# A change to a kernel

A Trainium2 kernel in Tile for eight cores. Each change is traced through the code before it is run; then its result is given, and at the end why.

## The reference

~~~python
import jax, jax.numpy as jnp
from jax import lax
import numpy as np
D_MODEL = 1024
BATCH = 1
SEQ = 1024
DEPTH = 1
D_MIX = D_MODEL
SB_HEADS = 8
SB_HEAD_DIM = 64
D_SB = SB_HEADS * SB_HEAD_DIM
D_RG = D_MIX - D_SB
RG_BLOCKS = 8
RG_BLOCK_DIM = D_RG // RG_BLOCKS
CONV_WIDTH = 4
RG_C = 8.0
D_IN_PROJ = 3 * D_SB + 2 * D_RG
Q_BLOCK = 128
PEER_HEADS = 8
PEER_N_KEYS = 128
PEER_N_EXPERTS = PEER_N_KEYS * PEER_N_KEYS
PEER_D_KEY = 256
PEER_HALF = PEER_D_KEY // 2
PEER_TOPK = 16
TOKEN_CHUNK = 128
EPS = 1e-6
kernel_name = "hymba_stickbreak_rglru_peer"
def rms_norm(x, g):
    xf = x.astype(jnp.float32)
    y = xf * lax.rsqrt(jnp.mean(xf * xf, axis=-1, keepdims=True) + EPS)
    return (y * g.astype(jnp.float32)).astype(x.dtype)
def stick_breaking_attention(q, k, v):
    B, H, S, Dh = q.shape
    nb = S // Q_BLOCK
    scale = Dh ** -0.5
    kpos = jnp.arange(S)
    def block(i):
        q_blk = lax.dynamic_slice_in_dim(q, i * Q_BLOCK, Q_BLOCK, axis=2)
        qpos = i * Q_BLOCK + jnp.arange(Q_BLOCK)
        causal = kpos[None, :] < qpos[:, None]
        z = jnp.einsum('bhqd,bhkd->bhqk', q_blk, k).astype(jnp.float32) * scale
        log_beta = jax.nn.log_sigmoid(z)
        log_one_minus = jnp.where(causal, jax.nn.log_sigmoid(-z), 0.0)
        suffix = lax.cumsum(log_one_minus, axis=3, reverse=True) - log_one_minus
        w = jnp.where(causal, jnp.exp(log_beta + suffix), 0.0)
        return jnp.einsum('bhqk,bhkd->bhqd', w.astype(v.dtype), v)
    out = lax.map(block, jnp.arange(nb))
    return out.transpose(1, 2, 0, 3, 4).reshape(B, H, S, Dh)
def causal_depthwise_conv(x, w, bias):
    S = x.shape[1]
    xp = jnp.pad(x, ((0, 0), (CONV_WIDTH - 1, 0), (0, 0)))
    y = xp[:, 0:S, :] * w[0]
    for j in range(1, CONV_WIDTH):
        y = y + xp[:, j:j + S, :] * w[j]
    return y + bias
def rg_lru(x, w_a, b_a, w_x, b_x, lam):
    B, S, C = x.shape
    xb = x.reshape(B, S, RG_BLOCKS, RG_BLOCK_DIM)
    r = jax.nn.sigmoid(jnp.einsum('bsni,nij->bsnj', xb, w_a).reshape(B, S, C) + b_a)
    i_gate = jax.nn.sigmoid(jnp.einsum('bsni,nij->bsnj', xb, w_x).reshape(B, S, C) + b_x)
    log_a = -RG_C * r.astype(jnp.float32) * jax.nn.softplus(-lam.astype(jnp.float32))
    a = jnp.exp(log_a)
    b = jnp.sqrt(-jnp.expm1(2.0 * log_a)) * (i_gate * x).astype(jnp.float32)
    def step(h, ab):
        a_t, b_t = ab
        h = a_t * h + b_t
        return h, h
    h0 = jnp.zeros((B, C), jnp.float32)
    _, hs = lax.scan(step, h0, (a.transpose(1, 0, 2), b.transpose(1, 0, 2)))
    return hs.transpose(1, 0, 2).astype(x.dtype)
def peer_ffn(x, w_query, sub_keys, expert_u, expert_v):
    B, S, D = x.shape
    T = B * S
    xt = x.reshape(T // TOKEN_CHUNK, TOKEN_CHUNK, D)
    def chunk(xc):
        q = jnp.einsum('td,dhk->thk', xc, w_query)
        q = q.reshape(TOKEN_CHUNK, PEER_HEADS, 2, PEER_HALF)
        s = jnp.einsum('thpk,hpnk->thpn', q, sub_keys).astype(jnp.float32)
        top_s, top_i = lax.top_k(s, PEER_TOPK)
        cand_s = top_s[:, :, 0, :, None] + top_s[:, :, 1, None, :]
        cand_i = top_i[:, :, 0, :, None] * PEER_N_KEYS + top_i[:, :, 1, None, :]
        cand_s = cand_s.reshape(TOKEN_CHUNK, PEER_HEADS, PEER_TOPK * PEER_TOPK)
        cand_i = cand_i.reshape(TOKEN_CHUNK, PEER_HEADS, PEER_TOPK * PEER_TOPK)
        best_s, best_pos = lax.top_k(cand_s, PEER_TOPK)
        idx = jnp.take_along_axis(cand_i, best_pos, axis=-1)
        g = jax.nn.softmax(best_s, axis=-1)
        u = jnp.take(expert_u, idx, axis=0)
        v = jnp.take(expert_v, idx, axis=0)
        act = jax.nn.gelu(jnp.einsum('td,thkd->thk', xc, u))
        return jnp.einsum('thk,thkd->td', (g * act).astype(v.dtype), v)
    y = lax.map(chunk, xt)
    return y.reshape(B, S, D)
def setup_float32(seed: int = 0) -> dict:
    key = jax.random.key(0)
    ks = jax.random.split(key, 24)
    f32 = jnp.float32
    def nrm(k, shape, scale):
        return jax.random.normal(k, shape, f32) * scale
    def gain(k, shape):
        return 1.0 + 0.02 * jax.random.normal(k, shape, f32)
    u_a = jax.random.uniform(ks[11], (DEPTH, D_RG), f32, 0.9, 0.999)
    a_base = u_a ** (1.0 / RG_C)
    rg_lambda = jnp.log(a_base) - jnp.log1p(-a_base)
    return {
        "x": jax.random.normal(ks[0], (BATCH, SEQ, D_MODEL), f32),
        "norm_mix": gain(ks[1], (DEPTH, D_MODEL)),
        "w_in": nrm(ks[2], (DEPTH, D_MODEL, D_IN_PROJ), D_MODEL ** -0.5),
        "q_norm": gain(ks[3], (DEPTH, SB_HEAD_DIM)),
        "k_norm": gain(ks[4], (DEPTH, SB_HEAD_DIM)),
        "conv_w": nrm(ks[5], (DEPTH, CONV_WIDTH, D_RG), CONV_WIDTH ** -0.5),
        "conv_b": nrm(ks[6], (DEPTH, D_RG), 0.01),
        "rg_w_a": nrm(ks[7], (DEPTH, RG_BLOCKS, RG_BLOCK_DIM, RG_BLOCK_DIM), RG_BLOCK_DIM ** -0.5),
        "rg_b_a": nrm(ks[8], (DEPTH, D_RG), 0.01),
        "rg_w_x": nrm(ks[9], (DEPTH, RG_BLOCKS, RG_BLOCK_DIM, RG_BLOCK_DIM), RG_BLOCK_DIM ** -0.5),
        "rg_b_x": nrm(ks[10], (DEPTH, D_RG), 0.01),
        "rg_lambda": rg_lambda,
        "out_norm_sb": gain(ks[12], (DEPTH, D_SB)),
        "out_norm_rg": gain(ks[13], (DEPTH, D_RG)),
        "w_out": nrm(ks[14], (DEPTH, D_MIX, D_MODEL), D_MIX ** -0.5),
        "norm_ffn": gain(ks[15], (DEPTH, D_MODEL)),
        "peer_w_query": nrm(ks[16], (DEPTH, D_MODEL, PEER_HEADS, PEER_D_KEY), D_MODEL ** -0.5),
        "peer_sub_keys": nrm(ks[17], (DEPTH, PEER_HEADS, 2, PEER_N_KEYS, PEER_HALF), PEER_HALF ** -0.5),
        "peer_u": nrm(ks[18], (DEPTH, PEER_N_EXPERTS, D_MODEL), D_MODEL ** -0.5),
        "peer_v": nrm(ks[19], (DEPTH, PEER_N_EXPERTS, D_MODEL), PEER_HEADS ** -0.5),
    }
def reference_float32(x, norm_mix, w_in, q_norm, k_norm, conv_w, conv_b, rg_w_a, rg_b_a,
              rg_w_x, rg_b_x, rg_lambda, out_norm_sb, out_norm_rg, w_out, norm_ffn,
              peer_w_query, peer_sub_keys, peer_u, peer_v):
    B, S, _ = x.shape
    for l in range(DEPTH):
        h = rms_norm(x, norm_mix[l])
        proj = jnp.einsum('bsd,de->bse', h, w_in[l])
        q = proj[:, :, 0:D_SB]
        k = proj[:, :, D_SB:2 * D_SB]
        v = proj[:, :, 2 * D_SB:3 * D_SB]
        x_rg = proj[:, :, 3 * D_SB:3 * D_SB + D_RG]
        g_rg = proj[:, :, 3 * D_SB + D_RG:D_IN_PROJ]
        def to_heads(t):
            return t.reshape(B, S, SB_HEADS, SB_HEAD_DIM).transpose(0, 2, 1, 3)
        qh = rms_norm(to_heads(q), q_norm[l])
        kh = rms_norm(to_heads(k), k_norm[l])
        o_sb = stick_breaking_attention(qh, kh, to_heads(v))
        o_sb = o_sb.transpose(0, 2, 1, 3).reshape(B, S, D_SB)
        x_rg = causal_depthwise_conv(x_rg, conv_w[l], conv_b[l])
        o_rg = rg_lru(x_rg, rg_w_a[l], rg_b_a[l], rg_w_x[l], rg_b_x[l], rg_lambda[l])
        o_rg = o_rg * jax.nn.gelu(g_rg)
        mixed = jnp.concatenate(
            [rms_norm(o_sb, out_norm_sb[l]), rms_norm(o_rg, out_norm_rg[l])], axis=-1)
        x = x + jnp.einsum('bse,ed->bsd', mixed, w_out[l])
        h = rms_norm(x, norm_ffn[l])
        x = x + peer_ffn(h, peer_w_query[l], peer_sub_keys[l], peer_u[l], peer_v[l])
    return x
_drawn_inputs = setup_float32
def setup_float32(seed=0):
    import zlib
    import numpy as np
    out = dict(_drawn_inputs(seed))
    spreads = {}
    factors = {'q_norm': 4.887,
     'k_norm': 5.635,
     'rg_b_a': 24.264,
     'rg_b_x': 8.0,
     'out_norm_sb': 10.563,
     'out_norm_rg': 10.247,
     'norm_ffn': 10.064}
    for name, (base, spread) in spreads.items():
        noise = np.random.default_rng([zlib.crc32(name.encode()), seed]).standard_normal(out[name].shape)
        drawn = base * np.exp(spread * noise) if base else spread * noise
        out[name] = __import__('jax').numpy.asarray(drawn.astype(out[name].dtype))
    for name, factor in factors.items():
        out[name] = (out[name] * factor).astype(out[name].dtype)
    return out
def setup_inputs():
    return {k: jnp.asarray(v).astype(jnp.bfloat16) for k, v in setup_float32(0).items()}
def reference(**inputs):
    out = reference_float32(**{k: v.astype(jnp.float32) for k, v in inputs.items()})
    return jax.tree.map(lambda v: v.astype(jnp.bfloat16), out)
~~~

## The kernel

This version passes the check below. Parts that the changes do not touch are left out, as marked.

~~~python
import concourse.bass as bass
import concourse.tile as tile
from concourse import mybir
from concourse.kernels.custom_comms import mesh
F32 = mybir.dt.float32
BF = mybir.dt.bfloat16
U32 = mybir.dt.uint32
ALU = mybir.AluOpType
ACT = mybir.ActivationFunctionType
AX = mybir.AxisListType
GROUPS = [list(range(8))]
ALL = ("core_a", "core_b", "hbm")
EPS = 1e-6
NEG = -1.0e9
def dbg(name, ap):
    pass
def input_shard_spec():
    return {
        "conv_w": (None, None, ALL),
        "conv_b": (None, ALL),
        "rg_w_a": (None, ALL, None, None),
        "rg_b_a": (None, ALL),
        "rg_w_x": (None, ALL, None, None),
        "rg_b_x": (None, ALL),
        "rg_lambda": (None, ALL),
        "peer_u": (None, ALL, None),
        "peer_v": (None, ALL, None),
    }
def kernel(tc, ins, outs):
    from contextlib import ExitStack
    with ExitStack() as es:
        _body(es, tc, ins, outs)
def _body(es, tc, ins, outs):
    nc = tc.nc
    V, S, G, T = nc.vector, nc.scalar, nc.gpsimd, nc.tensor
    out = outs[0]
    KB = 1024
    big = es.enter_context(tc.tile_pool(name="big", bufs=1))
    sm = es.enter_context(tc.tile_pool(name="sm", bufs=1))
    ps = es.enter_context(tc.tile_pool(name="ps", bufs=7, space=bass.MemoryType.PSUM))
    dr = es.enter_context(tc.tile_pool(name="dr", bufs=1, space=bass.MemoryType.DRAM))
    def bigt(shape, dt, off, name):
        return big.tile(shape, dt, offset=int(off * KB), name=name)
    def psum(shape=(128, 512), dt=F32):
        return ps.tile(list(shape), dt, name="pt", tag="pt")
    def psum1(shape):
        return ps.tile(list(shape), F32, name="po", tag="po", bufs=1)
    def powr(o, i, p):
        S.activation(out=o, in_=i, func=ACT.Ln)
        S.activation(out=o, in_=o, func=ACT.Exp, scale=p)
    pid = nc.sync.partition_id()
    pids = nc.scalar.partition_id()
    ENG = mybir.EngineType
    es.enter_context(tc.manual_schedule(engines={ENG.PE, ENG.Activation, ENG.DVE, ENG.Pool}))
    xT = bigt([128, 8, 1024], BF, 80, "xT")
    UT = [bigt([128, 8, 1024], BF, 16 * c, f"UT{c}") for c in range(2)]
# ... lines 57 to 60 left out
    def wload(q, p, g):
        q.dma_start(out=wdst[:, g], in_=wsrc[:, g, :, bass.ds(p * 64, 64)])
    def xload(k, q=nc.sync):
        q.dma_start_transpose(out=xT[:, k, :], in_=ins["x"][0][:, k * 128:(k + 1) * 128])
    wload(nc.scalar, pids, 0)
    wload(nc.scalar, pids, 1)
    cols = sm.tile([128, 16], BF, name="cols")
    xload(0)
    with nc.allow_non_contiguous_dma(reason="small vectors"):
        nc.sync.dma_start(out=cols[64:128, 0:1], in_=ins["k_norm"][0].rearrange("(p o) -> p o", o=1))
    for k in range(1, 8):
        xload(k)
    wload(nc.sync, pid, 2)
    wo = bigt([128, 8, 1024], BF, 64, "wo")
    nc.sync.dma_start(out=wo[0:64], in_=ins["w_out"][0, 0:512].rearrange("(r p) n -> p r n", p=64))
    nc.sync.dma_start(out=wo[64:128], in_=ins["w_out"][0, 512:1024].rearrange("(r p) n -> p r n", p=64))
    ksrc = ins["peer_sub_keys"][0].rearrange("h p n k -> (h p n) k")
    for c in range(2):
        nc.sync.dma_start_transpose(out=keysT[:, c * 8:(c + 1) * 8, :].rearrange("p a b -> p (a b)"), in_=ksrc[c * 1024:(c + 1) * 1024, :])
    def uload(c):
        for k in range(8):
            nc.sync.dma_start_transpose(out=UT[c][:, k, :], in_=ins["peer_u"][0][c * 1024:(c + 1) * 1024, k * 128:(k + 1) * 128])
    uload(0)
    gmix = sm.tile([128, 8], BF, name="gmix")
    gout = sm.tile([128, 8], BF, name="gout")
    wgate = sm.tile([128, 2, 64], BF, name="wgate")
    with nc.allow_non_contiguous_dma(reason="small vectors"):
        def c1(src):
            return src.rearrange("(p o) -> p o", o=1)
# ... lines 90 to 92 left out
    ident = sm.tile([128, 128], BF, name="ident")
    ones = sm.tile([128, 128], BF, name="ones")
    wrm = bigt([128, 512], BF, 141, "wrm")
    V.memset(wrm[:], 0.0)
    def warm(n):
        pt = psum()
        for _ in range(n):
            T.matmul(pt[:], wrm[:, 0:128], wrm[:], start=True, stop=True)
    def warm1(n):
        pt = psum1([128, 512])
        for _ in range(n):
            T.matmul(pt[:], wrm[:, 0:128], wrm[:], start=True, stop=True)
    tri = sm.tile([128, 128], BF, name="tri")
    cmask = sm.tile([128, 128], BF, name="cmask")
    bones = sm.tile([128, 128], BF, name="bones")
    cst = sm.tile([128, 4], F32, name="cst")
    pair = bigt([128, 128], F32, 191.5, "pair")
    one1 = sm.tile([1, 1], F32, name="one1")
# ... lines 111 to 115 left out
    bst = sm.tile([128, 2], BF, name="bst")
    mhalf = sm.tile([128, 8], F32, name="mhalf")
# ... lines 118 to 120 left out
    V.memset(bst[64:128, 1:2], 1.0 / 512)
    V.memset(cst[:, 0:1], EPS)
    V.memset(cst[:, 1:2], 1.0e-37)
    V.memset(cst[:, 2:3], 1.0)
    V.memset(cst[:, 3:4], 1.0e-19)
    V.memset(one1[:], 1.0)
    G.affine_select(out=ident[:], in_=ones[:], pattern=[[-1, 128]], compare_op=ALU.is_equal,
# ... lines 128 to 137 left out
    iota_b = sm.tile([128, 128], BF, name="iota_b")
# ... lines 139 to 153 left out
    def b3(t, n):
        return t[:].unsqueeze(2).broadcast_to([128, 8, n])
    PH = [slice(64, 128), slice(0, 64)]
    PG = [slice(0, 64), slice(64, 128)]
# ... lines 158 to 166 left out
    at = bigt([128, 512], F32, 156, "at")
    tt = bigt([128, 512], F32, 158, "tt")
    vv = bigt([128, 512], F32, 160, "vv")
    it = bigt([128, 512], BF, 162, "it")
    iy = bigt([128, 512], BF, 163, "iy")
# ... lines 172 to 179 left out
    sqb = bigt([128, 1024], BF, 186, "sqb")
    vt = bigt([128, 8, 64], BF, 188, "vt")
    exh = [bigt([128, 8, 64], BF, 189 + h, f"ex{h}") for h in range(2)]
    exf = [e[:].rearrange("p a b -> p (a b)") for e in exh]
    q2 = bigt([128, 1024], BF, 192, "q2")
    k2 = bigt([128, 1024], BF, 194, "k2")
    klo = bigt([128, 1024], BF, 196, "klo")
    G.memset(klo[64:128, :], 0.0)
    gmixf = sm.tile([128, 8], F32, name="gmixf")
    colsf = sm.tile([128, 16], F32, name="colsf")
    goutf = sm.tile([128, 8], F32, name="goutf")
    rcol = sm.tile([128, 8], F32, name="rcol")
    dg = sm.tile([128, 4, 64], BF, name="dg")
    spl = sm.tile([128, 4], F32, name="spl")
    H = [slice(0, 512), slice(512, 1024)]
    S.preload_act_table_set("natural_log_exp_and_others")
    V.tensor_copy(out=gmixf[:], in_=gmix[:])
    S.activation(out=sq[:, 0, :], in_=xT[:, 0, :], func=ACT.Square)
    for k0, k1 in ((0, 2), (2, 4), (4, 8)):
        K4 = slice(k0, k1)
        V.tensor_tensor(out=wqk32[:, K4], in0=wraw[:, K4, 0:128], in1=gmixf[:, K4].unsqueeze(2).broadcast_to([128, k1 - k0, 128]), op=ALU.mult)
        V.tensor_copy(out=wqkh[:, K4], in_=wqk32[:, K4])
        V.tensor_tensor(out=wqkl[:, K4], in0=wqk32[:, K4], in1=wqkh[:, K4], op=ALU.subtract)
    S.activation(out=sq[:, 1, :], in_=xT[:, 1, :], func=ACT.Square)
    pqk = [psum(), psum()]
    warm(14)
    pss = [psum(), psum()]
    def sqadd(o, i):
        V.tensor_tensor(out=sq[:, o, :], in0=sq[:, o, :], in1=sq[:, i, :], op=ALU.add)
    def qk(h, k):
        T.matmul(pqk[h][:], wqkh[:, k, :], xT[:, k, H[h]], start=k == 0, stop=False)
        T.matmul(pqk[h][:], wqkl[:, k, :], xT[:, k, H[h]], start=False, stop=k == 7)
    def pssmm(h):
        for i, o in enumerate((0, 7)):
            T.matmul(pss[h][:], ones[:], sq[:, o, H[h]], start=i == 0, stop=i == 1)
    for k in range(8):
        if 2 <= k < 8:
            S.activation(out=sq[:, k, :], in_=xT[:, k, :], func=ACT.Square)
        if k == 2:
            sqadd(0, 1)
        if k == 3:
            sqadd(2, 3)
            sqadd(0, 2)
        if k == 5:
            sqadd(4, 5)
        if k == 5:
            sqadd(0, 4)
        if k == 7:
            sqadd(0, 6)
            V.tensor_copy(out=colsf[:, 0:1], in_=cols[:, 0:1])
            V.tensor_copy(out=colsf[:, 2:10], in_=cols[:, 2:10])
            V.tensor_scalar(out=colsf[0:64, 0:1], in0=colsf[0:64, 0:1], scalar1=0.125, scalar2=None, op0=ALU.mult)
            V.tensor_scalar(out=spl[:, 0:1], in0=colsf[:, 9:10], scalar1=-1.0, scalar2=None, op0=ALU.mult)
            V.tensor_tensor(out=spl[:, 1:2], in0=spl[:, 0:1], in1=colsf[:, 9:10], op=ALU.min)
            S.activation(out=spl[:, 1:2], in_=spl[:, 1:2], func=ACT.Exp)
            S.activation(out=spl[:, 1:2], in_=spl[:, 1:2], func=ACT.Ln, bias=cst[:, 2:3])
        qk(0, k)
        if k >= 1:
            qk(1, k - 1)
    pssmm(0)
    qk(1, 7)
    G.tensor_tensor(out=wvgx[:, :, 128:192], in0=wraw[:, :, 192:256], in1=b3(gmixf, 64), op=ALU.mult)
    V.tensor_tensor(out=wvgx[:, :, 192:256], in0=wraw[:, :, 256:320], in1=b3(gmixf, 64), op=ALU.mult)
    G.tensor_copy(out=wvgx[:, :, 64:128], in_=wvgx[:, :, 192:256])
    G.tensor_tensor(out=wvgx[:, :, 0:64], in0=wraw[:, :, 128:192], in1=b3(gmixf, 64), op=ALU.mult)
    S.activation(out=sqb[:, H[0]], in_=pqk[0][:], func=ACT.Square)
    def rroww(h):
        S.activation(out=rrow[:, H[h]], in_=pss[h][:], func=ACT.Ln, scale=1.0 / 1024, bias=cst[:, 0:1])
        S.activation(out=rrow[:, H[h]], in_=rrow[:, H[h]], func=ACT.Exp, scale=-0.5)
    def eroww(h):
        V.tensor_scalar(out=erow[:, H[h]], in0=pss[h][:], scalar1=EPS / 1024, scalar2=EPS * EPS, op0=ALU.mult, op1=ALU.add)
    def rqkw(h):
        V.scalar_tensor_tensor(out=rqk[:, H[h]], in0=pq[h][:], scalar=1.0 / 64, in1=erow[:, H[h]], op0=ALU.mult, op1=ALU.add)
    S.activation(out=sqb[:, H[1]], in_=pqk[1][:], func=ACT.Square)
    pq = [psum(), psum()]
    T.matmul(pq[0][:], bones[:], sqb[:, H[0]], start=True, stop=True)
    pssmm(1)
    T.matmul(pq[1][:], bones[:], sqb[:, H[1]], start=True, stop=True)
    eroww(0)
    S.activation(out=rrow[:, H[0]], in_=pss[0][:], func=ACT.Ln, scale=1.0 / 1024, bias=cst[:, 0:1])
    rqkw(0)
    powr(rqk[:, H[0]], rqk[:, H[0]], -0.5)
    eroww(1)
    rqkw(1)
    S.activation(out=rrow[:, H[0]], in_=rrow[:, H[0]], func=ACT.Exp, scale=-0.5)
    rroww(1)
    powr(rqk[:, H[1]], rqk[:, H[1]], -0.5)
    S.preload_act_table_set("sigmoid_and_others")
    def dgj(js):
        for j in js:
            for h in range(2):
                G.tensor_scalar(out=dg[PH[h], j, :], in0=ident[PH[h], PH[h]], scalar1=colsf[PH[h], 2 + j:3 + j], scalar2=None, op0=ALU.mult)
    dgj(range(3))
    G.memset(gxb[0][:, 0:4], 0.0)
    pgx = [psum(), psum()]
    for h in range(2):
        if h:
            prc = psum1([128, 8])
            for a in range(8):
                for i, o in enumerate((0, 7)):
                    T.matmul(prc[:, a:a + 1], sq[:, o, a * 128:(a + 1) * 128], ones[:, 0:1], start=i == 0, stop=i == 1)
        for k in range(8):
            T.matmul(pgx[h][:], wvgx[:, k, 64 + 64 * h:192 + 64 * h], xT[:, k, H[h]], start=k == 0, stop=k == 7)
    def qkhl(h):
        V.scalar_tensor_tensor(out=qkn[:, H[h]], in0=pqk[h][:], scalar=colsf[:, 0:1], in1=rqk[:, H[h]], op0=ALU.mult, op1=ALU.mult)
        V.tensor_copy(out=k2[64:128, H[h]], in_=qkn[64:128, H[h]])
        G.tensor_copy(out=k2[0:64, H[h]], in_=qkn[64:128, H[h]])
        V.tensor_copy(out=q2[0:64, H[h]], in_=qkn[0:64, H[h]])
        G.tensor_tensor(out=klo[0:64, H[h]], in0=qkn[64:128, H[h]], in1=k2[64:128, H[h]], op=ALU.subtract)
        V.tensor_tensor(out=q2[64:128, H[h]], in0=qkn[0:64, H[h]], in1=q2[0:64, H[h]], op=ALU.subtract)
    qkhl(0)
    dgj(range(3, 4))
    for h in range(2):
        V.tensor_tensor(out=gxb[h][:, 4:516], in0=pgx[h][:], in1=rrow[:, H[h]], op=ALU.mult)
    V.tensor_scalar(out=rcol[:], in0=prc[:], scalar1=1.0 / 1024, scalar2=EPS, op0=ALU.mult, op1=ALU.add)
    V.tensor_copy(out=gxb[1][0:64, 0:4], in_=gxb[0][64:128, 512:516])
    def wofold(a, b):
        for r in range(a, b):
            V.tensor_scalar(out=wo[:, r, :], in0=wo[:, r, :], scalar1=goutf[:, r:r + 1], scalar2=None, op0=ALU.mult)
    blk = []
    off = 0
    for h in range(2):
        for j in reversed(range(4 * h + 4)):
            q0 = max(j * 128, h * 512)
            n = (h + 1) * 512 - q0
            blk.append((h, j, q0, n, off))
            off += n
    s_f = s_z[:].rearrange("p a b -> p (a b)")
    l_f = lhi[:].rearrange("p a b -> p (a b)")
    b_f = beta[:].rearrange("p a b -> p (a b)")
    po = {}
    rgp = {}
    zt = {}
    def zmm(b):
        h, j, q0, n, o = blk[b]
        pt = zt[b] = psum()
        diag = j * 128 >= h * 512
        T.matmul(pt[:, 0:n], k2[:, j * 128:(j + 1) * 128], q2[:, q0:q0 + n], start=True, stop=False)
        T.matmul(pt[:, 0:n], klo[:, j * 128:(j + 1) * 128], q2[:, q0:q0 + n], start=False, stop=not diag)
        if diag:
            T.matmul(pt[:, 0:128], ident[:], cmask[:], start=False, stop=True)
    def sig(b):
        h, j, q0, n, o = blk[b]
        S.activation(out=s_f[:, o:o + n], in_=zt[b][:, 0:n], func=ACT.Sigmoid, scale=-1.0)
        G.tensor_scalar(out=b_f[:, o:o + n], in0=s_f[:, o:o + n], scalar1=-1.0, scalar2=1.0, op0=ALU.mult, op1=ALU.add)
    def sigs(lo, hi):
        for b in range(lo, hi):
            sig(b)
    gf = bigt([128, 512], F32, 174, "gf")
    def garga(r):
        g_ = gxb[r][PG[r], 4:516]
        V.scalar_tensor_tensor(out=gu[PG[r]], in0=g_, scalar=2 * 0.7978845608028654 * 0.044715, in1=g_, op0=ALU.mult, op1=ALU.mult)
    def gargb(r):
        g_ = gxb[r][PG[r], 4:516]
        V.scalar_tensor_tensor(out=gu[PG[r]], in0=gu[PG[r]], scalar=2 * 0.7978845608028654, in1=g_, op0=ALU.add, op1=ALU.mult)
    for b in range(3):
        zmm(b)
    sigs(0, 3)
    G.tensor_tensor(out=rcol[:], in0=rcol[:], in1=mhalf[:], op=ALU.pow)
    garga(0)
    garga(1)
    gargb(0)
    gargb(1)
    V.tensor_scalar(out=spl[:, 0:1], in0=spl[:, 0:1], scalar1=0.0, scalar2=spl[:, 1:2], op0=ALU.max, op1=ALU.add)
    V.tensor_scalar(out=spl[:, 2:3], in0=spl[:, 0:1], scalar1=4.0, scalar2=None, op0=ALU.mult)
    V.tensor_scalar(out=spl[:, 3:4], in0=spl[:, 0:1], scalar1=-8.0, scalar2=None, op0=ALU.mult)
    pt = psum()
    for r in range(2):
        for jj in range(4):
            T.matmul(pt[PH[r]], dg[PH[r], jj, :], gxb[r][PH[r], 1 + jj:1 + jj + 512], start=jj == 0, stop=jj == 3)
    S.activation(out=yb[:], in_=pt[:], func=ACT.Identity, bias=colsf[:, 6:7])
    zmm(3)
    sig(3)
    for i, dst in ((0, rt), (1, it)):
        pt = psum()
        for r in range(2):
            T.matmul(pt[PH[r]], wgate[PH[r], i, :], yb[PH[r]], start=True, stop=True)
        S.activation(out=dst[:], in_=pt[:], func=ACT.Sigmoid, bias=colsf[:, 7 + i:8 + i])
    S.activation(out=tt[:], in_=rt[:], func=ACT.Tanh, scale=spl[:, 2:3])
    S.activation(out=gu[:], in_=gu[:], func=ACT.Sigmoid)
    S.preload_act_table_set("natural_log_exp_and_others")
    vps = []
    for h in range(2):
        vps.append(psum([128, 4, 64]))
        for a in range(4):
            for k in range(8):
                T.matmul(vps[h][:, a, :], xT[:, k, (4 * h + a) * 128:(4 * h + a + 1) * 128], wvgx[:, k, 0:64], start=k == 0, stop=k == 7)
    warm1(9)
    qkhl(1)
    V.tensor_tensor(out=iy[:], in0=it[:], in1=yb[:], op=ALU.mult)
    for r in range(2):
        G.tensor_tensor(out=gf[PH[r]], in0=gu[PG[r]], in1=gxb[r][PG[r], 4:516], op=ALU.mult)
    for h in range(2):
        V.tensor_tensor(out=vt[:, 4 * h:4 * h + 4, :], in0=vps[h][:], in1=rcol[:, 4 * h:4 * h + 4].unsqueeze(2).broadcast_to([128, 4, 64]), op=ALU.mult)
    V.tensor_copy(out=goutf[:], in_=gout[:])
    wofold(0, 3)
    lsum = {}
    state = {}
    lnsz = {0: 768, 3: 512, 4: 384, 6: 384, 7: 512, 8: 512, 9: 512, 10: 1024}
    def ln_blk(b):
        if b not in lnsz:
            return
        o, n = blk[b][4], lnsz[b]
        S.activation(out=l_f[:, o:o + n], in_=s_f[:, o:o + n], func=ACT.Ln, bias=cst[:, 1:2])
    def lblk(b):
        return l_f[:, blk[b][4]:blk[b][4] + blk[b][3]]
    def ls_blk(b):
        if b == 6:
# ... lines 388 to 398 left out
        V.tensor_tensor(out=t[:], in0=lblk(b), in1=lsum[b - 1], op=ALU.add)
        lsum[b] = t[:]
    def mm_blk(b):
        h, j, q0, n, o = blk[b]
        pt = psum()
        late = [lblk(e) for e in (range(b) if h == 0 else range(4, b if b < 8 else 4))]
        if b > 7:
            late.append(lsum[b - 1])
        T.matmul(pt[:, 0:n], tri[:], lblk(b), start=True, stop=not late)
        for i, l in enumerate(late):
            T.matmul(pt[:, n - l.shape[1]:n], ones[:], l, start=False, stop=i == len(late) - 1)
        state[b] = pt
    def ex_blk(b):
        exp_blk(b)
        mul_blk(b)
    def exp_blk(b):
        h, j, q0, n, o = blk[b]
        pt = state[b]
        state[b] = et = bigt([128, 512], BF, 132 + b % 5, f"et{b}")
        S.activation(out=et[:, 0:n], in_=pt[:, 0:n], func=ACT.Exp)
    def mul_blk(b):
        h, j, q0, n, o = blk[b]
        et = state[b]
        V.tensor_tensor(out=b_f[:, o:o + n], in0=b_f[:, o:o + n], in1=et[:, 0:n], op=ALU.mult)
    def av_blk(b):
        h, j, q0, n, o = blk[b]
        if h not in po:
            po[h] = psum1([64, 512])
            if n < 512:
                T.matmul(po[h][:], vt[:, 0, :], wrm[:], start=True, stop=False)
        T.matmul(po[h][:, 512 - n:512], vt[:, j, :], b_f[:, o:o + n], start=j == 4, stop=j == 0)
        if j == 0:
            S.copy(out=exf[h][0:64, :], in_=po[h][:])
    mxh = [bigt([128, 8, 64], BF, (142, 193)[h], f"mx{h}") for h in range(2)]
    osq = [bigt([128, 8, 64], BF, (143, 195)[h], f"osq{h}") for h in range(2)]
    x1h = [bigt([128, 512], F32, 176 + 2 * h, f"x1{h}") for h in range(2)]
    hnh = [bigt([128, 512], BF, 180 + h, f"hn{h}") for h in range(2)]
    xownh = [bigt([128, 512], BF, 182 + h, f"xown{h}") for h in range(2)]
    gffr = bigt([128, 512], BF, 184, "gffr")
    x1rh = [bigt([128, 4, 128], F32, 186 + 2 * h, f"x1r{h}") for h in range(2)]
    hT = bigt([128, 2, 8, 64], BF, 196, "hT")
    rdg = bigt([128, 2, 128], BF, 143.5, "rdg") if False else sm.tile([128, 2, 128], BF, name="rdg")
    hAh = [bigt([128, 8, 8, 64], BF, 144 + 8 * h, f"hA{h}") for h in range(2)]
    st = [sm.tile([128, 8], F32, name=f"st{h}") for h in range(2)]
    CP = [slice(0, 64), slice(64, 128)]
    wq = bigt([128, 8, 2048], BF, 32, "wq")
    WQ0 = 6
    wqs = ins["peer_w_query"][0].rearrange("(k p) h e -> p k (h e)", p=128)
    for c in range(2):
        nc.sync.dma_start(out=gffr[CP[c], :], in_=ins["norm_ffn"][0, c * 512:(c + 1) * 512].partition_broadcast(64))
    for h in range(2):
        nc.sync.dma_start(out=xownh[h][:], in_=ins["x"][0, bass.ds(pid * 64 + h * 512, 64), :].rearrange("t (c n) -> c t n", c=2))
    nc.sync.dma_start(out=wq[:, 0:WQ0, 0:1024], in_=wqs[:, 0:WQ0, 0:1024])
    dp = {}
    Q = [slice(0, 256), slice(256, 512)]
    def a2a(h):
        mesh.tile_mesh_alltoall_device(tc, mxh[h][:], exh[h][:], replica_groups=GROUPS, stream="a")
    def d_a(h, mid=None):
        V.tensor_tensor(out=osq[h][:], in0=mxh[h][:], in1=mxh[h][:], op=ALU.mult)
        if mid:
            mid()
        pn = psum([128, 2])
        for c in range(2):
            for r in range(8):
                T.matmul(pn[CP[c], :], osq[h][:, r, :], bst[:], start=r == 0, stop=r == 7)
        p12 = dp[h] = [[psum([128, 256]) for _ in range(2)] for _ in range(2)]
        for i, n in enumerate(Q):
            for r in range(8):
                for g in range(2):
                    for c in range(2):
                        T.matmul(p12[i][g][CP[c], :], mxh[h][PG[g], r, :], wo[PG[g], r, c * 512 + n.start:c * 512 + n.stop], start=r == 0, stop=r == 7)
        t = st[h]
        V.tensor_scalar(out=t[:, 4:6], in0=pn[:], scalar1=EPS, scalar2=None, op0=ALU.add)
        G.tensor_tensor(out=t[:, 4:6], in0=t[:, 4:6], in1=mhalf[:, 0:2], op=ALU.pow)
    def d_b(h, mid=None):
        xt_ = bigt([128, 512], F32, 170, f"xt{h}")
        jk = bigt([128, 512], F32, 172, f"jk{h}")
        p12, t = dp[h], st[h]
        for i, n in enumerate(Q):
            V.scalar_tensor_tensor(out=xt_[:, n], in0=p12[i][0][:], scalar=t[:, 4:5], in1=xownh[h][:, n], op0=ALU.mult, op1=ALU.add)
            V.scalar_tensor_tensor(out=x1h[h][:, n], in0=p12[i][1][:], scalar=t[:, 5:6], in1=xt_[:, n], op0=ALU.mult, op1=ALU.add)
            S.activation(out=jk[:, n], in_=x1h[h][:, n], func=ACT.Square, accum_out=t[:, i:i + 1])
            if i == 0:
                V.tensor_tensor(out=hnh[h][:, n], in0=x1h[h][:, n], in1=gffr[:, n], op=ALU.mult)
                if mid:
                    mid()
    def d_c(h, mid=None):
        t = st[h]
        pn = psum([128, 1])
        for i in range(2):
            T.matmul(pn[:], pair[:], t[:, i:i + 1], start=i == 0, stop=i == 1)
            if i == 0 and mid:
                mid()
        V.tensor_scalar(out=t[:, 3:4], in0=pn[:], scalar1=EPS, scalar2=None, op0=ALU.add)
        G.tensor_tensor(out=t[:, 3:4], in0=t[:, 3:4], in1=mhalf[:, 0:1], op=ALU.pow)
    def d_g(h):
        for n in Q[1:]:
            V.tensor_tensor(out=hnh[h][:, n], in0=x1h[h][:, n], in1=gffr[:, n], op=ALU.mult)
    def d_d(h):
        r = st[h][:, 3:4]
        V.tensor_scalar(out=rdg[:, 0, :], in0=ident[:], scalar1=r, scalar2=None, op0=ALU.mult)
        V.scalar_tensor_tensor(out=rdg[:, 1, :], in0=ident[:], scalar=r, in1=rdg[:, 0, :], op0=ALU.mult, op1=ALU.subtract)
        for a in range(2):
            pt = psum([128, 2, 128])
            for k in range(2):
                for i in range(2):
                    T.matmul(pt[:, k, :], hnh[h][:, (2 * a + k) * 128:(2 * a + k + 1) * 128], rdg[:, i, :], start=i == 0, stop=i == 1)
            V.tensor_copy(out=hT[:, h].rearrange("p (c k) t -> p k c t", c=2)[:, 2 * a:2 * a + 2], in_=pt[:].rearrange("p k (c t) -> p k c t", c=2))
    xds = []
    def resid(h):
        V.tensor_scalar(out=x1h[h][:, 0:1], in0=x1h[h][:, 0:1], scalar1=1.0, scalar2=None, op0=ALU.mult)
        xd = dr.tile([64, 1024], F32, name=f"xd{h}")
        for c in range(2):
            nc.sync.dma_start(out=xd[:, H[c]], in_=x1h[h][CP[c], :])
        if h == 0:
            nc.sync.dma_start(out=x1rh[h][:], in_=xd[:, :].rearrange("(m p) (f n) -> (p f) m n", m=4, f=8))
        else:
            nc.sync.dma_start(out=x1rh[h][:, 0:3, :], in_=xd[0:48, :].rearrange("(m p) (f n) -> (p f) m n", m=3, f=8))
        xds.append(xd)
    def ag(h):
        mesh.tile_mesh_allgather_device(tc, hAh[h][:].rearrange("p r k t -> p r (k t)"), hT[:, h].rearrange("p k t -> p (k t)"),
                                        "R p f -> S P R f".replace("P", "p"), replica_groups=GROUPS, stream="b")
    def wqload(a, b, c):
        V.memset(wq[:, a:b, 1024 * c:1024 * c + 1], 0.0)
        nc.sync.dma_start(out=wq[:, a:b, 1024 * c:1024 * c + 1024], in_=wqs[:, a:b, 1024 * c:1024 * c + 1024])
    qT = bigt([128, 16, 128], BF, 80, "qT")
    qps = {}
    def qmm(h, c, bs=range(8)):
        if (h, c) not in qps:
            qps[h, c] = psum([128, 8, 64])
        pt = qps[h, c]
        for b in bs:
            hp = c * 8 + b
            for k in range(8):
                T.matmul(pt[:, b, :], wq[:, k, hp * 128:(hp + 1) * 128], hT[:, h, k, :], start=k == 0, stop=k == 7)
    def qcopy(h, c):
        S.copy(out=qT[:, c * 8:c * 8 + 8, h * 64:(h + 1) * 64], in_=qps[h, c][:])
    def qproj(h, c):
        qmm(h, c)
        qcopy(h, c)
    NB = len(blk)
    S.activation(out=at[:], in_=rt[:], func=ACT.Exp, scale=spl[:, 3:4])
    S.activation(out=vv[:], in_=tt[:], func=ACT.Ln, bias=cst[:, 3:4])
    V.scalar_tensor_tensor(out=gi[:], in0=at[:], scalar=1.0, in1=iy[:], op0=ALU.add, op1=ALU.mult)
    ln_blk(0)
    for b in range(3):
        mm_blk(b)
    zmm(4)
    zmm(5)
    S.activation(out=vv[:], in_=vv[:], func=ACT.Exp, scale=0.5)
    V.tensor_tensor(out=vv[:], in0=gi[:], in1=vv[:], op=ALU.mult)
    ln_blk(3)
    mm_blk(3)
    zmm(6)
    wofold(3, 4)
    V.tensor_tensor_scan(out=tt[PH[0]], data0=at[PH[0]], data1=vv[PH[0]], initial=0.0, op0=ALU.mult, op1=ALU.add)
    ex_blk(0)
    ex_blk(1)
    av_blk(0)
    ex_blk(2)
    av_blk(1)
    ex_blk(3)
    V.tensor_tensor(out=exf[0][64:128, :], in0=tt[PH[0]], in1=gf[PH[0]], op=ALU.mult)
    V.tensor_copy(out=mxh[0][:, 0, 0:8], in_=UT[0][:, :, 1023])
    av_blk(2)
    av_blk(3)
    S.preload_act_table_set("sigmoid_and_others")
    a2a(0)
    wofold(4, 8)
    V.tensor_copy(out=spl[0:64, 1:2], in_=tt[64:128, 511:512])
    V.tensor_tensor_scan(out=tt[PH[1]], data0=at[PH[1]], data1=vv[PH[1]], initial=spl[0:64, 1:2], op0=ALU.mult, op1=ALU.add)
    for b in range(7, 12):
        zmm(b)
    warm1(3)
    sigs(4, 7)
    d_a(0, lambda: (wqload(WQ0, 8, 0), wqload(0, 6, 1)))
    sigs(7, 12)
    S.preload_act_table_set("natural_log_exp_and_others")
    ln_blk(4)
    warm1(2)
    for b in range(4, 6):
        mm_blk(b)
    d_b(0, lambda: ln_blk(6))
    d_g(0)
    ls_blk(6)
    d_c(0, lambda: (mm_blk(6), warm1(1)))
    ln_blk(7)
    exp_blk(4)
    exp_blk(5)
    ls_blk(7)
    warm1(2)
    mm_blk(7)
    d_d(0)
    ag(0)
    ln_blk(8)
# ... lines 594 to 608 left out
    for b in range(8, 12):
        ex_blk(b)
    for b in (7, 4, 5, 6):
        av_blk(b)
    V.tensor_tensor(out=exf[1][64:128, :], in0=tt[PH[1]], in1=gf[PH[1]], op=ALU.mult)
    V.tensor_copy(out=iota_b[:], in_=iota_i[:])
    A = bigt([128, 8, 16, 8, 16], BF, 112, "A")
    ups = {}
    order = [(h, c * 8 + i) for c in range(2) for h in range(2) for i in range(8)]
    def umm(g):
        half, i = order[g]
        pt = ups[g] = psum([128, 8, 64])
        for k in range(8):
            T.matmul(pt[:], UT[i // 8][:, k, (i % 8) * 128:(i % 8 + 1) * 128], hAh[half][:, :, k, :], start=k == 0, stop=k == 7)
    def ugelu(g):
        half, i = order[g]
        S.activation(out=A[:, half * 4:half * 4 + 4, i].rearrange("p m r t -> p r m t"),
                     in_=ups[g][:].rearrange("p r (m t) -> p r m t", m=4), func=ACT.Gelu_apprx_tanh)
    def ugroup(g):
        umm(g)
        ugelu(g)
    qcopy(0, 0)
    for b in range(8, 12):
        av_blk(b)
    a2a(1)
    qproj(0, 1)
    ugroup(0)
    V.tensor_copy(out=st[0][:, 0:4], in_=hAh[0][:, 0, 0, 0:4])
# ... lines 637 to 649 left out
    V.tensor_copy(out=st[1][:, 0:4], in_=hAh[1][:, 0, 0, 0:4])
    V.tensor_copy(out=hT[:, 1, 0, 0:4], in_=hT[:, 1, 0, 0:4])
    V.memset(UT[1][:, :, 0:1], 0.0)
    uload(1)
    resid(1)
    s_sb = bigt([128, 16, 128], F32, 160, "s_sb")
    for c in range(4):
        pt = psum([128, 4, 128])
        for b in range(4):
            hp = c * 4 + b
            T.matmul(pt[:, b, :], qT[:, hp, :], keysT[:, hp, :], start=True, stop=True)
        S.copy(out=s_sb[:, c * 4:c * 4 + 4, :], in_=pt[:])
    dbg("s", s_sb[:])
    top = bigt([128, 16, 16], F32, 168, "top")
# ... lines 664 to 678 left out
    gz = sm.tile([128, 8], F32, name="gz")
    G.tensor_copy(out=iota_e[:], in_=iota_b[:].unsqueeze(2).broadcast_to([128, 128, 16]))
    def top16(n, src, val, ind, rest):
        for g in range(0, n, 2):
            pr = [(g + i, rest[i]) for i in range(2)]
            for i, _ in pr:
                V.max(out=val[:, i, 0:8], in_=src[:, i, :])
            for i, _ in pr:
                V.max_index(out=ind[:, i, 0:8], in_max=val[:, i, 0:8], in_values=src[:, i, :])
            for i, o in pr:
                V.match_replace(out=o[:], in_to_replace=val[:, i, 0:8], in_values=src[:, i, :], imm_value=-3.0e38)
            for i, o in pr:
                V.max(out=val[:, i, 8:16], in_=o[:])
            for i, o in pr:
                V.max_index(out=ind[:, i, 8:16], in_max=val[:, i, 8:16], in_values=o[:])
    def topk():
        top16(16, s_sb, top, idx, [bigt([128, 128], F32, 174.5 + 0.5 * i, f"s2_{i}") for i in range(2)])
        G.tensor_copy(out=idx_e[:], in_=idx[:].unsqueeze(3).broadcast_to([128, 16, 16, 16]))
        topv = top[:].rearrange("p (h two) k -> p h two k", two=2)
        V.tensor_tensor(out=cand[:, :, 0:16], in0=topv[:, :, 1, :], in1=topv[:, :, 0, 0:1].broadcast_to([128, 8, 16]), op=ALU.add)
        V.tensor_tensor(out=cand[:, :, 16:24], in0=topv[:, :, 0, 8:16], in1=topv[:, :, 1, 0:1].broadcast_to([128, 8, 8]), op=ALU.add)
        V.tensor_tensor(out=cand[:, :, 24:80].rearrange("p h (a b) -> p h a b", b=8),
                        in0=topv[:, :, 0, 1:8].unsqueeze(3).broadcast_to([128, 8, 7, 8]),
                        in1=topv[:, :, 1, 0:8].unsqueeze(2).broadcast_to([128, 8, 7, 8]), op=ALU.add)
        top16(8, cand, best, pos, [bigt([128, 80], F32, 174.5 + 0.5 * i, f"c2_{i}") for i in range(2)])
    def lookup():
        V.tensor_tensor(out=ge[:], in0=best[:], in1=best[:, :, 0:1].broadcast_to([128, 8, 16]), op=ALU.subtract)
        S.activation(out=ge[:], in_=ge[:], func=ACT.Exp)
        V.tensor_scalar(out=dec[:, 0], in0=pos[:], scalar1=3, scalar2=None, op0=ALU.logical_shift_right)
        V.tensor_scalar(out=dec[:, 1], in0=pos[:], scalar1=7, scalar2=None, op0=ALU.bitwise_and)
        V.tensor_copy(out=decb[:], in_=dec[:])
        V.tensor_scalar(out=dt[:, 0], in0=decb[:, 0], scalar1=2.0, scalar2=8.0, op0=ALU.is_equal, op1=ALU.mult)
        V.tensor_scalar(out=dt[:, 1], in0=decb[:, 0], scalar1=1.0, scalar2=8.0, op0=ALU.is_equal, op1=ALU.mult)
        V.scalar_tensor_tensor(out=dt[:, 2], in0=dt[:, 0], scalar=0.125, in1=decb[:, 1], op0=ALU.mult, op1=ALU.mult)
        V.tensor_tensor(out=dt[:, 1], in0=dt[:, 1], in1=decb[:, 1], op=ALU.add)
        V.tensor_tensor(out=ab[:, :, 1, :], in0=dt[:, 1], in1=dt[:, 2], op=ALU.subtract)
        V.tensor_scalar(out=decb[:, 0], in0=decb[:, 0], scalar1=-2.0, scalar2=0.0, op0=ALU.add, op1=ALU.max)
        V.tensor_tensor(out=dt[:, 0], in0=dt[:, 0], in1=decb[:, 0], op=ALU.add)
        V.tensor_tensor(out=ab[:, :, 0, :], in0=dt[:, 0], in1=dt[:, 2], op=ALU.add)
        abv = ab[:].rearrange("p h x k -> p (h x) k")
        V.tensor_tensor(out=eq[:], in0=iota_e[:, 0:16, :].unsqueeze(1).broadcast_to([128, 16, 16, 16]),
                        in1=abv.unsqueeze(2).broadcast_to([128, 16, 16, 16]), op=ALU.is_equal)
        V.tensor_tensor(out=eq[:], in0=eq[:], in1=idx_e[:], op=ALU.mult)
# ... lines 722 to 726 left out
        V.tensor_reduce(out=gz[:], in_=ge[:], axis=AX.X, op=ALU.add)
        V.reciprocal(out=gz[:], in_=gz[:])
        V.tensor_tensor(out=gb[:].rearrange("p (h k) -> p h k", h=8), in0=ge[:], in1=gz[:].unsqueeze(2).broadcast_to([128, 8, 16]), op=ALU.mult)
        dbg("ij", ij[:])
        dbg("ge", gb[:])
    def ijg_t():
        pt = psum([128, 3, 128], BF)
        T.transpose(pt[:, 0, :], ij[:, 0].rearrange("p h k -> p (h k)"), ident[:])
        T.transpose(pt[:, 1, :], ij[:, 1].rearrange("p h k -> p (h k)"), ident[:])
        T.transpose(pt[:, 2, :], gb[:], ident[:])
        V.tensor_copy(out=ijg[:], in_=pt[:])
    oh = {}
    def onehot(c):
        ohj = bigt([128, 128, 16], BF, 32 + 8 * (c % 2), f"ohj{c}")
        ohi = bigt([128, 128, 16], BF, 36 + 8 * (c % 2), f"ohi{c}")
        ts = slice(c * 16, (c + 1) * 16)
        def row(x):
            return ijg[:, x, ts].unsqueeze(1).broadcast_to([128, 128, 16])
        V.tensor_tensor(out=ohj[:], in0=iota_e[:], in1=row(1), op=ALU.is_equal)
        V.tensor_tensor(out=ohi[:], in0=iota_e[:], in1=row(0), op=ALU.is_equal)
        V.tensor_tensor(out=ohi[:], in0=ohi[:], in1=row(2), op=ALU.mult)
        oh[c] = (ohj, ohi)
    wsb = {}
    wrb = {}
    def wmat(c):
# ... lines 752 to 756 left out
        for t4 in range(4):
            pt = psum([128, 4, 128])
            for t_ in range(4):
                tl = t4 * 4 + t_
                T.matmul(pt[:, t_, :], ohj[:, :, tl], ohi[:, :, tl], start=True, stop=True)
            o = (c % 2) * 16 + t4 * 4
            S.copy(out=wsb[m][:, :, :, o:o + 4].rearrange("p s i t -> p t (s i)"), in_=pt[:])
    def wexch(m):
        if m == 0:
            V.tensor_copy(out=wrb[0][:, 0, 0, 0:8], in_=UT[1][:, :, 1023])
        mesh.tile_mesh_alltoall_device(tc, wrb[m][:].rearrange("p s i t -> p s (i t)"), wsb[m][:].rearrange("p s i t -> p s (i t)"),
                                       replica_groups=GROUPS, stream="a")
    def hmul(mu):
        m, u = mu // 2, mu % 2
        V.tensor_tensor(out=A[:, mu], in0=A[:, mu],
                        in1=wrb[m][:, :, :, u * 16:(u + 1) * 16].rearrange("p r i t -> p i r t"), op=ALU.mult)
    def vmm(mu):
        pts = [psum(), psum()]
        for i in range(16):
            lt = A[:, mu, i].rearrange("p r t -> p (r t)")
            for h in range(2):
                T.matmul(pts[h][:], lt, Vt[:, i, h * 512:(h + 1) * 512], start=i == 0, stop=i == 15)
        return pts
    def vred(mu, pts):
        y = bigt([128, 1024], BF, 182 + 2 * (mu % 2), f"y{mu}")
        V.tensor_copy(out=y[:, 0:512], in_=pts[0][:])
        S.copy(out=y[:, 512:1024], in_=pts[1][:])
        red = sm.tile([128, 128], BF, name="red", tag="red", bufs=2)
        mesh.tile_mesh_reducescatter_device(tc, red[:], y[:], "R (S p) (f n) -> S (p f) n", sizes={"f": 8, "p": 16},
                                            replica_groups=GROUPS)
        return red
    def outv(mu):
        return out[0][(mu // 4) * 512:(mu // 4 + 1) * 512].rearrange("(r m p) d -> m r p d", r=8, m=4)[mu % 4]
    def vout(mu, red):
        fin = sm.tile([128, 128], BF, name="fin", tag="fin", bufs=2)
        V.tensor_tensor(out=fin[:], in0=red[:], in1=x1rh[mu // 4][:, mu % 4, :], op=ALU.add)
        gat = dr.tile([8, 128, 128], BF, name=f"gat{mu}")
        mesh.tile_mesh_allgather_device(tc, gat[:, :, :], fin[:], "R q n -> S R q n", replica_groups=GROUPS, stream="c")
        nc.sync.dma_start(out=outv(mu), in_=gat[:, :, :].rearrange("r (p f) n -> r p (f n)", f=8))
    def wstep(c):
        wmat(c)
        if c % 2:
            wexch(c // 2)
# ... lines 800 to 803 left out
    for i in range(0, 16, 4):
        nc.sync.dma_start(out=Vt[:, i:i + 4, :], in_=vsrc[:, i:i + 4, :])
    for g in range(5, 16):
        ugroup(g)
# ... lines 808 to 845 left out
    V.memset(x1l[:, 0:1], 0.0)
    nc.sync.dma_start(out=x1l[:], in_=xds[1][48:64, :])
    with nc.allow_low_precision(reason="sums of one 1 and zeros"):
        V.tensor_reduce(out=sel[:], in_=ident[:].rearrange("q (r p) -> q p r", r=8), axis=AX.X, op=ALU.add)
    def fsend(h, fin):
        gat = bigt([16, 8, 512], BF, 16 + 8 * h, f"gath{h}")
        mesh.tile_mesh_allgather_device(tc, gat[:], fin[:], "R p n -> S p R n", replica_groups=GROUPS, stream="c")
        nc.sync.dma_start(out=outv(7)[:, :, H[h]].rearrange("r p n -> p r n"), in_=gat[:])
    def vcols(a, b):
        pt = psum()
        for i in range(16):
            T.matmul(pt[:, 0:b - a], A[:, 7, i].rearrange("p r t -> p (r t)"), Vt[:, i, a:b], start=i == 0, stop=i == 15)
        return pt
    pt = vcols(0, 512)
    vout(6, reds[6])
    V.tensor_copy(out=y[:, 0:512], in_=pt[:])
    red = bigt([16, 512], BF, 2, "redh")
    mesh.tile_mesh_reducescatter_device(tc, red[:], y[:, 0:512], "R (S p) n -> S p n", sizes={"p": 16}, replica_groups=GROUPS)
    pt = vcols(512, 768)
    V.tensor_copy(out=x1p[:, 0, :], in_=x1l[:, 512:1024])
    V.tensor_tensor(out=x1p[:, 1, :], in0=x1l[:, 512:1024], in1=x1p[:, 0, :], op=ALU.subtract)
    V.tensor_copy(out=y[:, 512:768], in_=pt[:, 0:256])
    fin = bigt([16, 512], BF, 4, "finh")
    V.tensor_tensor(out=fin[:], in0=red[:], in1=x1l[:, 0:512], op=ALU.add)
    fsend(0, fin)
    pt = vcols(768, 1024)
    V.tensor_copy(out=y[:, 768:1024], in_=pt[:, 0:256])
    rx = bigt([128, 512], BF, 3, "rx")
    mesh.tile_mesh_alltoall_device(tc, rx[:], y[:, 512:1024], "R (S p) n -> S (R p) n", sizes={"p": 16}, replica_groups=GROUPS, stream="a")
    fin = bigt([16, 512], BF, 5, "finl")
    fps = [psum([16, 256]) for _ in Q]
    for f, n in zip(fps, Q):
        for i in range(2):
            T.matmul(f[:], ident[0:16, 0:16], x1p[:, i, n], start=i == 0, stop=False)
    for f, n, e in zip(fps, Q, (V.tensor_copy, S.copy)):
        T.matmul(f[:], sel[:], rx[:, n], start=False, stop=True)
        e(out=fin[:, n], in_=f[:])
    fsend(1, fin)
~~~

## The check

Each version is built for the chip and then run in the instruction-level simulator with its race detector on. The run must end, and the outputs must be finite and agree with the reference within bounds. A version can fail by a data race, a semaphore race, a deadlock, NaN or inf, wrong values, a read of memory that it has not written, or a refusal by the build. The simulator fills memory that was never written with NaN and refuses most reads of bytes that still belong to an earlier tile. Tile gives a tile its slot at its first write; tiles of one tag take their slots in the order in which the code first writes them, while other ready work may be reordered; a deadlock over slots is found when the kernel is built.

## Change 1, to the kernel above

~~~diff
--- before.py
+++ after.py
@@ -231,8 +231,6 @@
             V.tensor_scalar(out=colsf[0:64, 0:1], in0=colsf[0:64, 0:1], scalar1=0.125, scalar2=None, op0=ALU.mult)
             V.tensor_scalar(out=spl[:, 0:1], in0=colsf[:, 9:10], scalar1=-1.0, scalar2=None, op0=ALU.mult)
             V.tensor_tensor(out=spl[:, 1:2], in0=spl[:, 0:1], in1=colsf[:, 9:10], op=ALU.min)
-            S.activation(out=spl[:, 1:2], in_=spl[:, 1:2], func=ACT.Exp)
-            S.activation(out=spl[:, 1:2], in_=spl[:, 1:2], func=ACT.Ln, bias=cst[:, 2:3])
         qk(0, k)
         if k >= 1:
             qk(1, k - 1)
@@ -264,6 +262,8 @@
     S.activation(out=rrow[:, H[0]], in_=rrow[:, H[0]], func=ACT.Exp, scale=-0.5)
     rroww(1)
     powr(rqk[:, H[1]], rqk[:, H[1]], -0.5)
+    S.activation(out=spl[:, 1:2], in_=spl[:, 1:2], func=ACT.Exp)
+    S.activation(out=spl[:, 1:2], in_=spl[:, 1:2], func=ACT.Ln, bias=cst[:, 2:3])
     S.preload_act_table_set("sigmoid_and_others")
     def dgj(js):
         for j in js:
@@ -332,9 +332,9 @@
     def gargb(r):
         g_ = gxb[r][PG[r], 4:516]
         V.scalar_tensor_tensor(out=gu[PG[r]], in0=gu[PG[r]], scalar=2 * 0.7978845608028654, in1=g_, op0=ALU.add, op1=ALU.mult)
-    for b in range(3):
+    for b in range(2):
         zmm(b)
-    sigs(0, 3)
+    sigs(0, 2)
     G.tensor_tensor(out=rcol[:], in0=rcol[:], in1=mhalf[:], op=ALU.pow)
     garga(0)
     garga(1)
@@ -348,13 +348,15 @@
         for jj in range(4):
             T.matmul(pt[PH[r]], dg[PH[r], jj, :], gxb[r][PH[r], 1 + jj:1 + jj + 512], start=jj == 0, stop=jj == 3)
     S.activation(out=yb[:], in_=pt[:], func=ACT.Identity, bias=colsf[:, 6:7])
-    zmm(3)
-    sig(3)
+    zmm(2)
+    sig(2)
     for i, dst in ((0, rt), (1, it)):
         pt = psum()
         for r in range(2):
             T.matmul(pt[PH[r]], wgate[PH[r], i, :], yb[PH[r]], start=True, stop=True)
         S.activation(out=dst[:], in_=pt[:], func=ACT.Sigmoid, bias=colsf[:, 7 + i:8 + i])
+    zmm(3)
+    sig(3)
     S.activation(out=tt[:], in_=rt[:], func=ACT.Tanh, scale=spl[:, 2:3])
     S.activation(out=gu[:], in_=gu[:], func=ACT.Sigmoid)
     S.preload_act_table_set("natural_log_exp_and_others")
@@ -429,6 +431,26 @@
         T.matmul(po[h][:, 512 - n:512], vt[:, j, :], b_f[:, o:o + n], start=j == 4, stop=j == 0)
         if j == 0:
             S.copy(out=exf[h][0:64, :], in_=po[h][:])
+    ph = {}
+    def av_half(b, c):
+        h, j, q0, n, o = blk[b]
+        c0 = c.start
+        if c0 not in ph:
+            ph[c0] = psum([64, 256]) if c0 else psum1([64, 256])
+            T.matmul(ph[c0][:], vt[:, 0, :], wrm[:, 0:256], start=True, stop=False)
+        a = max(512 - n, c0)
+        if a < c.stop:
+            T.matmul(ph[c0][:, a - c0:256], vt[:, j, :], b_f[:, o + a - 512 + n:o + c.stop - 512 + n], start=False, stop=j == 0)
+    def last_blk(b):
+        h, j, q0, n, o = blk[b]
+        pt = state[b]
+        et = bigt([128, 512], BF, 132 + b % 5, f"et{b}")
+        for c in Q:
+            S.activation(out=et[:, c], in_=pt[:, c], func=ACT.Exp)
+            V.tensor_tensor(out=b_f[:, o + c.start:o + c.stop], in0=b_f[:, o + c.start:o + c.stop], in1=et[:, c], op=ALU.mult)
+            av_half(b, c)
+        for c in Q:
+            S.copy(out=exf[h][0:64, c], in_=ph[c.start][:])
     mxh = [bigt([128, 8, 64], BF, (142, 193)[h], f"mx{h}") for h in range(2)]
     osq = [bigt([128, 8, 64], BF, (143, 195)[h], f"osq{h}") for h in range(2)]
     x1h = [bigt([128, 512], F32, 176 + 2 * h, f"x1{h}") for h in range(2)]
@@ -443,12 +465,13 @@
     CP = [slice(0, 64), slice(64, 128)]
     wq = bigt([128, 8, 2048], BF, 32, "wq")
     WQ0 = 6
+    WQ1 = 3
     wqs = ins["peer_w_query"][0].rearrange("(k p) h e -> p k (h e)", p=128)
     for c in range(2):
         nc.sync.dma_start(out=gffr[CP[c], :], in_=ins["norm_ffn"][0, c * 512:(c + 1) * 512].partition_broadcast(64))
     for h in range(2):
         nc.sync.dma_start(out=xownh[h][:], in_=ins["x"][0, bass.ds(pid * 64 + h * 512, 64), :].rearrange("t (c n) -> c t n", c=2))
-    nc.sync.dma_start(out=wq[:, 0:WQ0, 0:1024], in_=wqs[:, 0:WQ0, 0:1024])
+    nc.sync.dma_start(out=wq[:, 0:WQ1, 0:1024], in_=wqs[:, 0:WQ1, 0:1024])
     dp = {}
     Q = [slice(0, 256), slice(256, 512)]
     def a2a(h):
@@ -540,31 +563,31 @@
     S.activation(out=at[:], in_=rt[:], func=ACT.Exp, scale=spl[:, 3:4])
     S.activation(out=vv[:], in_=tt[:], func=ACT.Ln, bias=cst[:, 3:4])
     V.scalar_tensor_tensor(out=gi[:], in0=at[:], scalar=1.0, in1=iy[:], op0=ALU.add, op1=ALU.mult)
+    S.activation(out=vv[:], in_=vv[:], func=ACT.Exp, scale=0.5)
     ln_blk(0)
     for b in range(3):
         mm_blk(b)
     zmm(4)
     zmm(5)
-    S.activation(out=vv[:], in_=vv[:], func=ACT.Exp, scale=0.5)
     V.tensor_tensor(out=vv[:], in0=gi[:], in1=vv[:], op=ALU.mult)
+    V.tensor_copy(out=mxh[0][:, 0, 0:8], in_=UT[0][:, :, 1023])
     ln_blk(3)
     mm_blk(3)
     zmm(6)
-    wofold(3, 4)
     V.tensor_tensor_scan(out=tt[PH[0]], data0=at[PH[0]], data1=vv[PH[0]], initial=0.0, op0=ALU.mult, op1=ALU.add)
+    V.memset(wq[:, WQ1:WQ0, 0:1], 0.0)
+    nc.sync.dma_start(out=wq[:, WQ1:WQ0, 0:1024], in_=wqs[:, WQ1:WQ0, 0:1024])
+    V.tensor_tensor(out=exf[0][64:128, :], in0=tt[PH[0]], in1=gf[PH[0]], op=ALU.mult)
     ex_blk(0)
     ex_blk(1)
-    av_blk(0)
     ex_blk(2)
-    av_blk(1)
-    ex_blk(3)
-    V.tensor_tensor(out=exf[0][64:128, :], in0=tt[PH[0]], in1=gf[PH[0]], op=ALU.mult)
-    V.tensor_copy(out=mxh[0][:, 0, 0:8], in_=UT[0][:, :, 1023])
-    av_blk(2)
-    av_blk(3)
+    for b in range(3):
+        for c in Q:
+            av_half(b, c)
+    last_blk(3)
     S.preload_act_table_set("sigmoid_and_others")
     a2a(0)
-    wofold(4, 8)
+    wofold(3, 8)
     V.tensor_copy(out=spl[0:64, 1:2], in_=tt[64:128, 511:512])
     V.tensor_tensor_scan(out=tt[PH[1]], data0=at[PH[1]], data1=vv[PH[1]], initial=spl[0:64, 1:2], op0=ALU.mult, op1=ALU.add)
     for b in range(7, 12):
~~~

### Trace

**Step 1. Hunks in order.**
- Exp and Ln on `spl[:, 1:2]` move from the k==7 branch to after the second `powr`, before the sigmoid table preload.
- `zmm(2)`/`sig(2)` move behind the conv matmuls; `zmm(3)`/`sig(3)` move behind the gates. Tag `pt` order changes.
- New `ph`, `av_half`, `last_blk`: two [64,256] PSUM tiles, one on `po`, one on `pt`.
- The first `wq` load shrinks to rows 0:3; rows 3:6 come later behind a DVE memset.
- The Exp on `vv`, the `mxh[0]` copy and the `exf[0]` upper-half product move earlier; `wofold(3,4)` joins `wofold(3,8)`.

**Step 2. `spl`.** Does each reader still see Exp and Ln done? The input comes from `op=ALU.min` on DVE at k==7. The result is read as `scalar2=spl[:, 1:2]` after the `gargb` calls, still later in the code. Both activations sit before `S.preload_act_table_set("sigmoid_and_others")`, so the natural-log/exp set is active. No ACT instruction before them waits for that DVE reader. Closed.

**Step 3. Scores and gates.** Blocks 0..3 are (j=3, n=128, o=0), (2, 256, 128), (1, 384, 384), (0, 512, 768). All use half 0 of `q2`, `k2`, `klo`, written by `qkhl(0)`. PE order is z0, z1, conv, z2, gate0, gate1, z3; ACT order is sig0, sig1, `yb`, sig2, `rt`, `it`, sig3, Tanh. Gate0 waits for `yb`, which waits for conv only, so there is no cycle. `ln_blk(0)` reads 768 columns, exactly blocks 0..2; `ln_blk(3)` reads 512. Every sigmoid precedes both.

**Step 4. Columns of `av_half`.** Are all columns of `ph` covered once per block?
- b=0, n=128: c=0:256 gives a=384, not below 256, so only the zero matmul runs. c=256:512 gives a=384, output 128:256, source o:o+128.
- b=1, n=256: first half a=256, skipped; second half output 0:256, source o:o+256.
- b=2, n=384: first half a=128, output 128:256, source o:o+128; second half output 0:256, source o+128:o+384.
- b=3, n=512: the two halves, sources o:o+256 and o+256:o+512, with `stop=j == 0` true.

Widths match. The opening matmul `vt[:, 0, :]` by `wrm[:, 0:256]` writes zeros to all 256 columns with start, and `wrm` is the memset zero tile at 141, still used by later `warm1` calls. The Trainium skill's PSUM page says `first_mm` clears the bits of the whole bank in the written quadrants; each `ph` tile has its own bank, so neither half clears the other's sum. The later matmuls have `start=False` and add.

**Step 5. `last_blk`.** Each half does Exp from `state[3]`, multiplies into `b_f`, then `av_half`. PE waits for that DVE product. The two copies write `exf[0][0:64]` in halves, from partitions 0:64 of PSUM. ACT reading `state[3]` while PE fills `ph` touches different banks. `state[3]` keeps the PSUM tile and nothing printed reads it afterwards. `Q` is assigned before the first call. ACT may read and PE may write these memories, and DVE gets SBUF operands in the product. Closed.

**Step 6. Slots of `pt` (7).** Does the additional tile close a wait cycle? After the vps tiles: m0, m1, m2, z4, z5, m3, z6 fill seven. `ph[256]` needs one freed by an Exp of m0..m2; those `ex_blk` calls precede it and need no AV result. Next z7, z8, z9, z10, z11. If slots are taken as they become free: m1, m2, m3 serve z7..z9, the `ph[256]` slot serves z10 after its copy, and z11 waits for `sig(4)`. That copy needs only matmuls issued before z7. If slots rotate: `ph[256]` follows m0, z7 m1, z8 m2, z9 z4, z10 z5, z11 m3. Here z9 waits for `sig(4)`, which comes after `last_blk` on ACT and needs only z4.

In `d_a`, `pn` and four `p12` tiles follow. Their slots come from z5, z6, `ph[256]` and z7..z9, released by sigs and, for `ph[256]`, by its copy, which depend on none of `p12`. `d_c` and `mm_blk(6)` then reuse `pn` and `p12`, read by DVE earlier. For the earlier part, z3 follows `pgx` or an already freed tile, also acyclic.

**Step 7. Tag `po` (1).** `warm1(9)` is followed by `ph[0]`, whose last reader is the first copy in `last_blk`, then `warm1(3)`. `prc` was read into `rcol` on DVE before. `po[1]` opens later with block 7, n=512 and start at j==4, so `po` lacking key 0 harms nothing.

**Step 8. `wq`.** Rows 0:3, 3:6 and 6:8 of the first 1024 columns are all written; `wqload(WQ0, 8, 0)` still starts at 6. The memset touches column 0 of rows 3:6, disjoint from the first load, and the second load follows it through the write-after-write dependency Tile tracks. Could the earlier memset wait for an old occupant of 32..64 KiB? Tiles used between the new place and `wqload` are `at`, `tt`, `vv`, `gf`, `et`, `vt`, `exh` and `wo`, all printed elsewhere, or `s_z`, `lhi`, `beta`, `k2`, which outlive the old `wqload` place as well and so cannot lie there. Some offsets are left out, but this excludes a DVE cycle.

**Step 9. Early `mxh[0]` copy.** It is its tile's first write, at 142 KiB. The same reasoning excludes a late occupant: `gi` was last read by the product just before, `gxb` by the earlier `gf` products. `UT[0]` comes from the early `uload(0)`, which needs nothing after this point. `a2a(0)` remains behind the copy, so the ordering against the `UT[0]` transposes is kept.

**Step 10. Remaining moves.** The `exf[0][64:128]` product follows the scan on partitions 64:128 and precedes `a2a(0)`; the copies fill the other 64 partitions. `vv` still goes Ln, Exp, multiply. `wofold(3, 8)` covers rows 3..7 once and `d_a`, first reader of `wo`, comes after it. Block 3's `et` at 135 KiB keeps its place.

**Step 11. Forecast.** No fault survived. The riskiest access is the accumulation into `ph[256]` on the shared tag; the zeroing matmul with `start=True` and the copies ahead of `a2a(0)` close both its values and its slot. A pass is expected, with residual risk in the left-out offsets.

Verdict before the run: it passes the check (chance of passing: 88 in 100).

### Result

The version passed the check.

## Why change 1 passed

A near version gave wrong values:

~~~text
AssertionError: relative error 5.470289e-01 > 2e-2
assert 0.5470288744763633 < 0.02
~~~

From that version to this one:

~~~diff
--- before.py
+++ after.py
@@ -588,5 +588,5 @@
     S.preload_act_table_set("sigmoid_and_others")
     a2a(0)
-    wofold(4, 8)
+    wofold(3, 8)
     V.tensor_copy(out=spl[0:64, 1:2], in_=tt[64:128, 511:512])
     V.tensor_tensor_scan(out=tt[PH[1]], data0=at[PH[1]], data1=vv[PH[1]], initial=spl[0:64, 1:2], op0=ALU.mult, op1=ALU.add)
~~~

The place where the near version breaks is the row coverage of the output weight. Each `wofold(a, b)` scales `wo[:, r, :]` in place by `goutf[:, r:r + 1]`, so every one of the eight rows must be folded exactly once before `d_a(0)` multiplies by `wo`. The change deletes `wofold(3, 4)`. Rows 0 to 2 keep `wofold(0, 3)`, and the widened `wofold(3, 8)` covers rows 3 to 7: 3 + 5 = 8, none twice. The fold is issued after `a2a(0)` but before `d_a(0)`, and Tile orders the matmuls behind these DVE writes.

The near version differs only in `wofold(4, 8)`. Row 3 then stays unscaled in the matmuls of `d_a`, in both partition halves, so 128 of the 1024 mixed channels lack their output-norm gain. The reference draws those gains around 10.563 and 10.247, so the loss is large. That fits the message, finite values with relative error 5.470289e-01 against 2e-2; no race or unwritten read is reported, since `wo` is loaded in full. The deciding rule comes from the code: each row of `wo` takes its gain once.

The other accumulation risk is closed too: the `start=True` zero matmul covers all 256 columns of each `ph` tile, and later matmuls add.

On a chip. No chip run of this version is shown, and a pass in the simulator leaves that open.

The trace in hindsight. Step 10 decided it: "`wofold(3, 8)` covers rows 3..7 once", which with the untouched `wofold(0, 3)` gives all eight rows; the near run confirms that this line matters. Step 11 ranked `ph[256]` as riskiest; the pass supports that check.

Step 8 is false where it says that `s_z`, `lhi`, `beta`, `k2` "outlive the old `wqload` place": `k2` is last read in `zmm`, whose last calls, blocks 7 to 11, precede `d_a`. Its printed offset of 194 KiB, outside 32 to 64, closes the point instead. The list of tiles in step 8 is also incomplete: `q2` (192), `klo` (196), `wrm` (141), `mxh[0]` (142) and `osq[0]` (143) are used in that stretch too, and their printed offsets lie outside 32 to 64 as well. Step 8 leaned partly on left-out offsets. The pass shows, for the build and simulator, no deadlock over the slots of step 6 and no fault from the moved writes of steps 8 and 9; it does not tell which of the two slot orders in step 6 was taken.

To carry over. When an in-place scaling of weight rows is split over several calls and one call is removed, add up the ranges of the remaining calls and confirm that each row is scaled exactly once before the first matmul that reads it.
